# A change to a kernel

A Trainium2 kernel in raw Bass. Each change is traced through the code before it is run; then its result is given, and at the end why.

## The inputs

From the reference program:

~~~python
D_MODEL = 1024
BATCH = 1
SEQ = 256
DEPTH = 2
DEC_BATCH = 8
DEC_SEQ = 4
PAST_LEN = 2048
PAGE_SIZE = 128
W_A = D_MODEL // 2
CONV_A = 3
W_B = D_MODEL // 2
POOL_WINDOWS = (2, 4, 8, 16)
N_POOL_GROUPS = len(POOL_WINDOWS)
POOL_GROUP = W_B // N_POOL_GROUPS
POOL_BUF = max(POOL_WINDOWS) - 1
W_C = D_MODEL
LRU_HEADS = 8
LRU_HEAD_DIM = W_C // LRU_HEADS
CONV_C = 4
LRU_C = 8.0
W_D = D_MODEL // 2
CONV_D = 31
N_BRANCH = 4
IN_A = 3 * W_A
IN_B = W_B
IN_C = 2 * W_C
IN_D = 2 * W_D
IN_G = N_BRANCH * D_MODEL
OFF_B = IN_A
OFF_C = OFF_B + IN_B
OFF_D = OFF_C + IN_C
OFF_G = OFF_D + IN_D
IN_TOTAL = OFF_G + IN_G
PEER_HEADS = 8
N_KEYS = 128
N_EXPERTS = N_KEYS * N_KEYS
KEY_DIM = 128
PEER_TOPK = 16
PEER_BLOCK = 256
EPS = 1e-6
kernel_name = 'hybrid_conv_pool_rglru_conformer_peer_step'
~~~

The reference program's inputs, by name, type and shape:

~~~text
x_prompt: float32 [1, 256, 1024]
x_sample: float32 [8, 4, 1024]
state_conv_a: float32 [2, 8, 2, 512]
state_pool: float32 [2, 8, 15, 512]
state_conv_c: float32 [2, 8, 3, 1024]
state_lru_h: float32 [2, 8, 1024]
state_conv_d: float32 [2, 8, 30, 512]
norm1_g: float32 [2, 1024]
w_in: float32 [2, 1024, 9216]
b_gate: float32 [2, 4096]
conv_a_w: float32 [2, 3, 512]
pool_w: float32 [2, 4, 128, 128]
pool_scale: float32 [2, 512]
conv_c_w: float32 [2, 4, 1024]
conv_c_b: float32 [2, 1024]
lru_wa: float32 [2, 8, 128, 128]
lru_ba: float32 [2, 1024]
lru_wi: float32 [2, 8, 128, 128]
lru_bi: float32 [2, 1024]
lru_lambda: float32 [2, 1024]
conv_d_w: float32 [2, 31, 512]
conv_d_b: float32 [2, 512]
ln_d_g: float32 [2, 512]
ln_d_b: float32 [2, 512]
w_pa: float32 [2, 512, 1024]
w_pb: float32 [2, 512, 1024]
w_pc: float32 [2, 1024, 1024]
w_pd: float32 [2, 512, 1024]
w_out: float32 [2, 1024, 1024]
norm2_g: float32 [2, 1024]
peer_wq: float32 [2, 1024, 2048]
peer_keys: float32 [2, 8, 2, 128, 128]
peer_u: float32 [2, 16384, 1024]
peer_v: float32 [2, 16384, 1024]
final_g: float32 [1024]
~~~

## The kernel

This version passes the check below. Parts that the changes do not touch are left out, as marked.

~~~python
from contextlib import ExitStack
import concourse.bass as bass
from concourse import mybir
F32 = mybir.dt.float32
F32R = mybir.dt.float32r
U32 = mybir.dt.uint32
ALU = mybir.AluOpType
ACT = mybir.ActivationFunctionType
AX = mybir.AxisListType
P = 128
DM = 1024
KC = DM // P
TP, NB, TS = 256, 8, 4
T = TP + NB * TS
DEPTH = 2
EPS = 1e-6
RING = 4
W_A = W_B = W_D = DM // 2
CA = W_A // P
CC = DM // P
CONV = {"a": 3, "c": 4, "d": 31}
POOL_BUF = 15
PAD = {"a": 2, "b": POOL_BUF, "c": 3, "d": 30}
CHUNKS = {"a": CA, "b": CA, "c": CC, "d": CA}
LRU_C = 8.0
HEADS, TOPK, NKEYS = 8, 16, 128
HK = HEADS * TOPK
HC = HEADS * 2
TILES = 3
# ... lines 30 to 38 left out
PCOL = {}
_n = 0
for _name, _w in PARAMS:
    PCOL[_name] = _n
    _n += _w
NPAR = _n
SECTIONS = [("B", 1, (8, 8, 8, 8)), ("C", 4, (8, 8, 8, 8)), ("S", 1, (4, 8, 4, 4)), ("D", 2, (8, 8, 8, 8)),
# ... lines 46 to 50 left out
GROUPS = {name: groups for name, groups, _ in SECTIONS}
# ... lines 52 to 78 left out
class Steps:
    def __init__(self, eng, sem):
        self.eng, self.sem, self.n, self.var = eng, sem, 0, 0
    def did(self, ins):
        ins.then_inc(self.sem, 1)
        self.n += 1
    def settle(self):
        self.eng.wait_ge(self.sem, self.n + self.var)
    def restart(self):
        self.eng.wait_ge(self.sem, self.n)
        self.eng.sem_clear(self.sem)
        self.n = 0
    def loop(self, count, body, per):
        before = self.n
        with self.eng.Fori(0, count) as i:
            self.var = i * per
            body(i)
            assert self.n == before + per, (self.n - before, per)
        self.var = 0
        self.n = before + per * count
def build(nc, w_first, x_in, params_in, final_in, pool_first, ext_in, h0_in, w_in, w_pool, w_lru, w_ab, w_c, w_d, w_out,
          w_q, w_keys, w_u, w_v, x_keep, y_out, ext_out, h_out):
    with ExitStack() as ctx:
        def sem(name):
            return ctx.enter_context(nc.semaphore(name))
        words = 57040
        start = (nc.sbuf_base + 31) // 32 * 32
        ctx.enter_context(nc.sbuf_tensor("arena", [P, words], F32))
# ... lines 107 to 127 left out
        par = keep("par", [NPAR])
# ... lines 129 to 134 left out
        iota16 = keep("iota16", [TOPK])
        iota_tiles = keep("iota_tiles", [P])
        routed = place("routed", NKEYS * T, [TILES, 3, HK])
# ... lines 138 to 157 left out
        d_val, d_gate, cd = over("d_val", "d_val", CA), over("d_gate", "d_gate", CA), over("cd", "cd", CA)
        ua = over("ua", "ua", 3 * CA)
        xconv, yg, rg, ig, aa = (over(n, n, CC) for n in ("xconv", "yg", "rg", "ig", "aa"))
        p_b, y_a = over("p_b", "p_b", CA), over("y_a", "y_a", CA)
        y_b = over("y_b", "p_b", CA)
        wins = [place(f"win{i}", offs["d_gate"] + i * 512, [row("b")])[:, :] for i in range(2)]
        prod_flat = place("prod_flat", offs["prod"], [4 * T])[:, :]
        yb_flat = place("yb_flat", offs["yb_high"], [CA * T])[:, :]
# ... lines 166 to 169 left out
        pair = {"p_b": (over("pb_high", "prod", CA, F32R), over("pb_low", "y_a", CA, F32R)),
# ... lines 171 to 178 left out
        h_last = place("h_last", o_stat + 2 * T, [CC, 1 + NB])
        h0 = place("h0", o_stat + 2 * T + 72, [CC, NB])
        h0a = place("h0a", o_stat + 2 * T + 136, [CC, NB])
        lru = place("lru", o_stat + 2 * T + 200, [8, CC])
# ... lines 183 to 189 left out
        eq = place("eq", o_r + 6144, [HK * TOPK])[:, :]
# ... lines 191 to 198 left out
        posf = place("posf", o_r + 11520, [2, HK])
# ... lines 200 to 203 left out
        bank = [ctx.enter_context(nc.psum_tensor(f"bank{i}", [P, 512], F32)) for i in range(8)]
        first_in, rest_in, par_in = sem("first_in"), sem("rest_in"), sem("par_in")
        x_here = sem("x_here")
        setup_loaded, setup_made = sem("setup_loaded"), sem("setup_made")
        landed = [sem(f"landed{s}") for s in range(RING)]
        gates_free, lru_a = sem("gates_free"), sem("lru_a")
        high_done, low_done = sem("high_done"), sem("low_done")
        half_done = sem("half_done")
        evacuated = sem("evacuated")
        x_raw, x_high, x_saved, x_loaded = (sem(n) for n in ("x_raw", "x_high", "x_saved", "x_loaded"))
        q_low_out = sem("q_low_out")
        q_high_out, c_high_out, c_low_out = (sem(n) for n in ("q_high_out", "c_high_out", "c_low_out"))
        ext_loaded, padded = sem("ext_loaded"), sem("padded")
        squared, sums, rooted, normed = (sem(n) for n in ("squared", "sums", "rooted", "normed"))
        softplus_exp, softplus_arg, softplus_done = sem("softplus_exp"), sem("softplus_arg"), sem("softplus_done")
        d_conv, ln_sum1, ln_centred, ln_squared, ln_sum2, ln_scaled, silu_done = (
# ... lines 220 to 225 stand in the diff
            sem(n) for n in ("scores_done", "scores_out", "selected", "weighed", "gated"))
        turned, turned_out, onehots, spread, spread_out = (
            sem(n) for n in ("turned", "turned_out", "onehots", "spread", "spread_out"))
        odd_onehots, spread_kept, during_gated, tile_gated = (
            sem(n) for n in ("odd_onehots", "spread_kept", "during_gated", "tile_gated"))
        next_high, next_low = sem("next_high"), sem("next_low")
        stored, v_step, route_step = sem("stored"), sem("v_step"), sem("route_step")
        first_sem, last_sem = landed[0], route_step
        def pcol(name, c, n=1):
            return par[:, PCOL[name] + c:PCOL[name] + c + n]
# ... lines 236 to 245 left out
        def by_seq(v):
            return v[:, TP:T].rearrange("p (b t) -> p b t", b=NB)
        def by_seq_all(v):
            return v[:, :, TP:T].rearrange("p c (b t) -> p c b t", b=NB)
        def norm_square(act, c):
            nc.scalar.activation(sq[:, c, :], x[:, c, :], ACT.Square).then_inc(squared, 1)
# ... lines 252 to 263 left out
        def norm_scale(dve, n, gain, split=True):
            for k in range(KC + 1):
                if k < KC:
                    nc.vector.scalar_tensor_tensor(xnf[:, k, :], x[:, k, :], gain[:, k:k + 1], stat[:, 0, :],
                                                   ALU.mult, ALU.mult).then_inc(x_raw, 1)
# ... lines 269 to 282 left out
        def next_low_parts(pool):
            for s in range(2):
                for half in range(2):
                    slot = 2 * s + half
                    pool.wait_ge(next_high, slot + 1)
                    nc.gpsimd.tensor_tensor(w_low[slot][:, :, :], raw[s][:, 4 * half:4 * half + 4, :],
                                            w_high[slot][:, :, :].bitcast(F32), ALU.subtract).then_inc(next_low, 1)
            pool.wait_ge(next_low, 4)
        with nc.Block() as block:
            @block.sync
            def _(sp):
                sp.dma_start(x[:, :, :], x_in.rearrange("p (k t) -> p k t", k=KC)).then_inc(x_here, 16)
                sp.dma_start(par[:, :], params_in[0]).then_inc(par_in, 16)
# ... lines 296 to 339 left out
        with nc.Fori(0, DEPTH) as layer:
            with nc.Block() as block:
                @block.sync
                def _(sp):
# ... lines 344 to 350 left out
                    for s in range(RING):
                        nc.sync.sem_inc(landed[s], 16)
# ... lines 353 to 356 left out
                    sp.dma_start(h0[:, :, :], h0_in[layer]).then_inc(ext_loaded, 16)
# ... lines 358 to 400 left out
                    sp.dma_start(par[:, :], params_in[layer + 1]).then_inc(par_in, 16)
# ... lines 402 to 405 left out
                def _(pool):
# ... lines 407 to 424 left out
                    nc.gpsimd.sem_inc(low_done, 4)
# ... lines 426 to 465 left out
                def _(pe):
                    res = [bank[s][:, 0:T] for s in range(8)]
                    def product(out, high, low, moving, start, stop):
# ... lines 469 to 509 left out
                            tile("C", g, s, res[s], "x")
                    n = 0
                    for s, src in enumerate(("p_b", "xconv", "xconv", "xconv")):
# ... lines 513 to 516 left out
                        for k0, wh, wl, count in halves("S", 0, s):
                            k0 += 4 * (s == 3)
                            for k in range(4):
                                if s > 0 and k % 2 == 0:
                                    pe.wait_ge(c_conv, (k0 + k) // 2 + 1)
                                if n >= 4:
                                    pe.wait_ge(extra_out, n - 3)
# ... lines 524 to 532 left out
                            tile("A", g, s, res[s], "x")
                    def branch_pairs(name, src, g):
                        turn = BRANCHES[name][1]
                        for s in range(0, RING, 2):
                            pe.wait_ge(evacuated, 2 * g + (EVAC[name] + s // 2 - 1))
                            tile(name, g, s, res[s], "x", evac=False)
                            pe.wait_ge(y_ready, turn + 1)
                            pe.wait_ge(gates_free, 2 * g + (KC * turn + s // 2 + 1))
                            tile(name, g, s + 1, res[5 + s], src, evac=False)
                    def branch(name, src):
                        with pe.Fori(0, GROUPS[name]) as g:
                            branch_pairs(name, src, g)
                    def ln_sum(of, signal):
# ... lines 546 to 552 stand in the diff
                    pe.wait_ge(d_conv, 1)
                    ln_sum(cd, ln_sum1)
                    with pe.Fori(1, 3) as g:
                        branch_pairs("XA", "a", g)
                    pe.wait_ge(ln_squared, 1)
                    ln_sum(d_gate, ln_sum2)
                    branch_pairs("XA", "a", 3)
# ... lines 560 to 566 left out
                    pe.wait_ge(y_ready, 3 + CA)
# ... lines 568 to 590 left out
                    for s in range(RING):
                        for _, wh, wl, count in halves("KEYS", 0, s):
                            for tt in range(TILES):
# ... lines 594 to 601 left out
                                last.then_inc(*((scores_done, 1) if tt < TILES - 1 else (half_done, count)))
# ... lines 603 to 684 left out
                def _(act):
                    A = nc.scalar.activation
                    def split(grp, s, width=8):
                        act.wait_ge(landed[s], 16 * grp + 16)
                        for half in range(width // 4):
                            act.wait_ge(half_done, 8 * grp + (2 * s + half - 3))
                            A(w_high[2 * (s % 2) + half][:, :, :], raw[s][:, 4 * half:4 * half + 4, :], ACT.Copy)\
                                .then_inc(high_done, 2 if width == 4 else 1)
                    def ahead(name, g, s, following=(8, 8)):
                        if s < 2:
                            split(group(name, g), s + 2, WIDTH[name][s + 2])
                        else:
                            split(group(name, g) + 1, s - 2, following[s - 2])
                    def step(name, g, s, out, func=ACT.Copy, following=(8, 8), signal=evacuated, **kw):
                        ahead(name, g, s, following)
                        act.wait_ge(half_done, 2 * number(name, g, s) + 2)
                        A(out, bank[s][:, 0:T], func, **kw).then_inc(signal, 1)
                    nc.scalar.sem_inc(high_done, 4)
                    norm_high(act, 0)
                    act.wait_ge(ext_loaded, 16 * 5)
                    def into_ext(m, name, g, s, c):
                        ahead(name, g, s)
                        act.wait_ge(half_done, 2 * number(name, g, s) + 2)
                        A(prompt_of(ext[m], m, c), bank[s][:, 0:TP], ACT.Copy)
# ... lines 709 to 720 stand in the diff
                                 following=(8, 8) if g == 0 else WIDTH["S"][:2])
                    n = 0
                    for s in range(RING):
                        for half in range(WIDTH["S"][s] // 4):
                            for k in range(4):
                                if k < 3:
                                    act.wait_ge(extra_done, n - n // 4 + 1)
                                else:
                                    act.wait_ge(half_done, 2 * number("S", 0, s) + (half + 1 if WIDTH["S"][s] == 8 else 2))
                                src = bank[4 + n % 4][:, 0:T]
                                c = 4 * half + k + 4 * (s == 3)
                                if s == 0:
                                    ins = A(y_b[:, c, :], src, ACT.Identity, scale=pcol("pool_scale", c))
# ... lines 734 to 741 stand in the diff
                    act.wait_ge(extra_out, 20)
# ... lines 743 to 766 stand in the diff
                            act.wait_ge(gates_free, c + (KC * (turn - 1) + 3))
                        step(name, g, s, gates[:, c, :], ACT.Sigmoid, following=following,
                             bias=par[:, bass.ds(c + (PCOL["b_gate"] + KC * number_of), 1)])
                    def branch_group(name, g, following=None):
                        following = following or WIDTH[name][:2]
                        for s in range(0, RING, 2):
                            gate_of(name, g, s, 2 * g + s // 2, following)
                            ahead(name, g, s + 1, following)
                    for name, after in (("XB", "XC"), ("XC", "XA")):
                        with act.Fori(0, GROUPS[name] - 1) as g:
                            branch_group(name, g)
                        branch_group(name, GROUPS[name] - 1, WIDTH[after][:2])
# ... lines 779 to 781 left out
                    A(d_gate, cd, ACT.Square).then_inc(ln_squared, 1)
                    branch_group("XA", 2)
                    branch_group("XA", 3, WIDTH["DG"][:2])
                    act.wait_ge(y_ready, 3)
                    for m in "bcda":
                        act.dma_start(ext_out[m][layer], ext[m][:, :, TP:TP + tail(m)]).then_inc(stored, 16)
                    act.dma_start(h_out[layer], h_last[:, :, :]).then_inc(stored, 16)
# ... lines 789 to 793 left out
                    for s in range(RING):
                        gate_of("DG", 1, s, 4 + s, WIDTH["DP"][:2])
                        if s == 0:
                            act.wait_ge(ln_scaled, 1)
                            for c in range(CA):
                                if c > 1:
                                    act.wait_ge(y_ready, 3 + c - 1)
                                A(bank[4 + 2 * (c % 2)][:, 0:T], cd[:, c, :], ACT.Silu, bias=pcol("ln_b", c),
                                  scale=pcol("ln_g", c)).then_inc(silu_done, 1)
                    def merged_high(c):
                        act.wait_ge(chunk_summed, c + 1)
                        A(m_high[:, c, :], bank[4 + c % RING][:, 0:T], ACT.Copy).then_inc(chunk_high, 1)
# ... lines 806 to 836 left out
                    A(routed[:, :, 2, :], routed[:, :, 2, :], ACT.Exp).then_inc(weighed, 1)
# ... lines 838 to 845 left out
                    for m in range(DURING):
# ... lines 847 to 849 left out
                        for half in range(2):
# ... lines 851 to 853 left out
                            if half == 1:
                                A(acts[:, BEFORE + m, :], bank[s][:, 0:T], ACT.Gelu_apprx_tanh).then_inc(evacuated, 1)
# ... lines 856 to 865 left out
                    def c_split(i, slot):
                        A(c_high[:, slot, :], acts[:, i, :], ACT.Copy).then_inc(c_high_out, 1)
# ... lines 868 to 915 left out
                def _(dve):
                    V = nc.vector
                    steps = Steps(dve, v_step)
                    did, settle = steps.did, steps.settle
                    def conv_tap(m, sums, out, bias):
                        e, n = ext[m], CHUNKS[m]
                        col = PCOL["conv_" + m]
                        def tap(j, last=False):
                            for c in range(n):
                                w = par[:, bass.ds(j * n + (col + c), 1)]
                                pr = e[:, c, bass.ds(j, TP)]
                                if isinstance(j, int) and j == 0:
                                    b = pcol(bias, c) if bias else 0.0
                                    did(V.tensor_scalar(sums[c], pr, w, b, ALU.mult, ALU.add))
                                else:
# ... lines 931 to 960 stand in the diff
                    def split(src, name, signal=None):
                        high, low = pair[name]
                        did(V.tensor_copy(high, src))
                        settle()
                        last = V.tensor_tensor(low, src, high.bitcast(F32), ALU.subtract)
                        if signal is None:
                            did(last)
                        else:
                            last.then_inc(signal, 1)
# ... lines 970 to 975 stand in the diff
                    for c in range(CA):
                        src, dst, valid = ext["b"][:, c, :], wins[0], 0
                        for level in range(c + 1):
                            d = 1 << level
                            valid += d
                            did(V.tensor_tensor(dst[:, valid:row("b")], src[:, valid:row("b")],
                                                src[:, valid - d:row("b") - d], ALU.add))
                            settle()
                            src, dst = dst, wins[1] if dst is wins[0] else wins[0]
                        w = 2 << c
                        a = PAD["b"]
                        win = src[:, a + TP:row("b")].rearrange("p (b w) -> p b w", b=NB)[:, :, a:a + TS]
                        did(V.scalar_tensor_tensor(p_b[:, c, 16:TP], src[:, a + 16:a + TP], 1.0 / w,
                                                   ext["b"][:, c, a + 16:a + TP], ALU.mult, ALU.subtract))
                        did(V.scalar_tensor_tensor(by_seq(p_b[:, c, :]), win, 1.0 / w, samples_of(ext["b"], "b", c),
                                                   ALU.mult, ALU.subtract))
                        did(V.tensor_tensor(p_b[:, c, 0:16], src[:, a:a + 16], first_cnt[:, c, :], ALU.mult))
                        settle()
# ... lines 994 to 1009 stand in the diff
                            did(V.tensor_copy(xc_high[:, c:c + 2, :], xconv[:, c:c + 2, :]))
                        if c > 0:
# ... lines 1012 to 1076 stand in the diff
                        c = 2 * g + s // 2
                        dve.wait_ge(half_done, 2 * number(name, g, s) + 2)
                        dve.wait_ge(evacuated, 2 * g + (EVAC[name] + s // 2 + 1))
                        out = acc[:, c, :] if turn == 0 else bank[s][:, 0:T]
                        V.tensor_tensor(out, bank[4 + s][:, 0:T], gates[:, c, :], ALU.mult).then_inc(gates_free, 1)
                        for j in taps:
                            settle()
                            d_tap(j, isinstance(j, int) and j == CONV["d"] - 1)
                        if turn > 0:
                            dve.wait_ge(gates_free, c + (KC * turn + 3))
                            did(V.tensor_tensor(acc[:, c, :], acc[:, c, :], bank[s][:, 0:T], ALU.add))
                            if not taps:
                                settle()
                    dve.wait_ge(evacuated, EVAC["A"] + 12)
                    a_sums = [bank[1 + c // 2 * 2][:, c % 2 * TP:(c % 2 + 1) * TP] for c in range(CA)]
                    a_tap = conv_tap("a", a_sums, y_a, None)
                    gb, gc, xv = ua[:, 0:CA, :], ua[:, CA:2 * CA, :], ua[:, 2 * CA:3 * CA, :]
                    def a_part(c):
                        if c == 0:
                            did(V.tensor_tensor(prompt_of(ext["a"], "a"), gc[:, :, 0:TP], xv[:, :, 0:TP], ALU.mult))
# ... lines 1097 to 1103 stand in the diff
                        elif c == 5:
                            for i in range(2):
                                did(V.tensor_tensor(y_a[:, 2 * i:2 * i + 2, 0:TP],
                                                    bank[1 + 2 * i][:, :].rearrange("p (c t) -> p c t", c=2),
                                                    gb[:, 2 * i:2 * i + 2, 0:TP], ALU.mult))
                            did(V.tensor_tensor(by_seq_all(y_a), by_seq_all(y_a), by_seq_all(gb), ALU.mult))
# ... lines 1110 to 1126 stand in the diff
                        for s in (1, 3):
                            merge("XA", g, s, [])
                    for s in (1, 3):
                        merge("XA", 0, s, [])
                    dve.wait_ge(ln_sum1, 1)
                    V.scalar_tensor_tensor(cd, bank[4][:, 0:T].unsqueeze(1).to_broadcast([P, CA, T]), -1.0 / W_D, cd, ALU.mult, ALU.add)\
                     .then_inc(ln_centred, 1)
                    before = steps.n
                    with dve.Fori(1, GROUPS["XA"]) as g:
                        steps.var = g * 2 - 2
# ... lines 1137 to 1140 left out
                    V.sem_inc(merges_done, 1)
# ... lines 1142 to 1147 left out
                    for c in range(CA):
# ... lines 1149 to 1152 left out
                        V.tensor_tensor(d_low[:, c, :], silu, d_high[:, c, :].bitcast(F32), ALU.subtract)\
                         .then_inc(y_ready, 1)
                    m_high, m_low = pair["merged"]
                    dve.wait_ge(evacuated, EVAC["DG"] + KC)
                    for c in range(KC + 1):
# ... lines 1158 to 1161 left out
                        if c > 0:
                            dve.wait_ge(chunk_high, c)
                            V.tensor_tensor(m_low[:, c - 1, :], bank[4 + (c - 1) % RING][:, 0:T],
                                            m_high[:, c - 1, :].bitcast(F32), ALU.subtract).then_inc(chunk_merged, 1)
                        if c < KC:
                            settle()
                            V.tensor_tensor(b, b, acc[:, c, :], ALU.add).then_inc(chunk_summed, 1)
                    for g in range(2):
                        for s in range(RING):
                            dve.wait_ge(half_done, 2 * number("OUT", g, s) + 2)
                            c = 4 * g + s
                            V.tensor_tensor(x[:, c, :], x[:, c, :], bank[s][:, 0:T], ALU.add).then_inc(evacuated, 1)
# ... lines 1174 to 1179 left out
                    with dve.Fori(0, 4) as g:
                        for s in range(RING):
                            dve.wait_ge(q_high_out, RING * g + (s + 1))
                            c = 4 * g + s
                            V.tensor_tensor(q_low[:, c, 0:T], bank[s][:, 0:T], q_high[:, c, 0:T].bitcast(F32),
                                            ALU.subtract).then_inc(q_low_out, 1)
                    n = 0
                    for s in range(RING):
                        for tt in range(TILES):
                            if tt < TILES - 1:
                                dve.wait_ge(scores_done, 2 * s + tt + 1)
# ... lines 1191 to 1197 left out
                    did_r, settle_r = routing.did, routing.settle
# ... lines 1199 to 1214 left out
                    def route(tt):
# ... lines 1216 to 1222 left out
                        first = v4[:, :, 0, :].unsqueeze(3).to_broadcast([P, HEADS, TOPK, TOPK])
                        second = v4[:, :, 1, :].unsqueeze(2).to_broadcast([P, HEADS, TOPK, TOPK])
                        did_r(V.tensor_tensor(cand.rearrange("p h (a b) -> p h a b", a=TOPK), first, second, ALU.add))
                        settle_r()
                        for q in range(HEADS // 4):
                            top16(lambda r: cand[:, 4 * q + r, :], lambda r: best[:, 4 * q + r, :],
                                  lambda r: pos[:, 4 * q + r, :])
                        pf = pos[:, :, :].rearrange("p h k -> p (h k)")
                        did_r(V.tensor_scalar(posab[:, 0, :], pf, 4, None, ALU.logical_shift_right))
                        did_r(V.tensor_scalar(posab[:, 1, :], pf, 15, None, ALU.bitwise_and))
                        settle_r()
# ... lines 1234 to 1254 stand in the diff
                    w3 = routed[:, :, 2, :].rearrange("p t (h k) -> p t h k", h=HEADS)
                    d3 = denom[:, :].rearrange("p (t h) -> p t h", t=TILES)
                    did(V.tensor_reduce(d3, w3, AX.X, ALU.add))
                    settle()
                    did(V.reciprocal(denom[:, :], denom[:, :]))
                    settle()
                    V.tensor_tensor(w3, w3, d3.unsqueeze(3).to_broadcast([P, TILES, HEADS, TOPK]), ALU.mult)\
                     .then_inc(gated, 1)
                    dve.wait_ge(turned, 1)
                    for j in range(3):
                        last = V.tensor_copy(selT[:, j, :], bank[4 + j][:, 0:T])
# ... lines 1266 to 1281 left out
                    def weigh(k):
                        a = acts[:, 0:BEFORE, 4 * k:4 * k + 4]
                        V.tensor_tensor(a, a, bank[4 + k % 2][:, :].rearrange("p (t i) -> p i t", t=4)[:, 0:BEFORE, :],
                                        ALU.mult).then_inc(spread_out, 1)
# ... lines 1286 to 1325 left out
                    def result(c):
                        V.tensor_tensor(x[:, c, :], x_back[:, c, :], bank[c][:, 0:T], ALU.add).then_inc(x_ready, 1)
                    for t in range(RING * GROUPS["VC"]):
                        for slot in range(RING):
                            low_activations(4 * t + NKEYS + slot, 4 * t + slot, slot)
                        if t + 1 in VC_SQUARES:
                            if t + 1 == VC_SQUARES[0]:
                                dve.wait_ge(half_done, 2 * number("VB", GROUPS["VB"] - 1, 3) + 2)
# ... lines 1334 to 1430 left out
~~~

## The check

Each version is built for the chip and then run in the instruction-level simulator with its race detector on. The run must end, and the outputs must be finite and agree with the reference within bounds. A version can fail by a data race, a semaphore race, a deadlock, NaN or inf, wrong values, a read of memory that it has not written, or a refusal by the build. The simulator fills memory that was never written with NaN and refuses most reads of bytes that still belong to an earlier tile.

## Change 1, to the kernel above

~~~diff
--- before.py
+++ after.py
@@ -220,6 +220,7 @@
             sem(n) for n in ("d_conv", "ln_sum1", "ln_centred", "ln_squared", "ln_sum2", "ln_scaled", "silu_done"))
         pooled, extra_done, extra_out, c_conv = (sem(n) for n in ("pooled", "extra_done", "extra_out", "c_conv"))
         lru_exp, lru_ratio, lru_root, y_ready = (sem(n) for n in ("lru_exp", "lru_ratio", "lru_root", "y_ready"))
+        ig_ready, scanned = sem("ig_ready"), sem("scanned")
         merges_done, chunk_summed, chunk_high = (sem(n) for n in ("merges_done", "chunk_summed", "chunk_high"))
         chunk_merged, x_ready = sem("chunk_merged"), sem("x_ready")
         scores_done, scores_out, selected, weighed, gated = (
@@ -546,7 +547,7 @@
                         for k in range(CA):
                             last = nc.tensor.matmul(res[4], ones[:, :], of[:, k, :], start=(k == 0), stop=(k == CA - 1))
                         last.then_inc(signal, 1)
-                    pe.wait_ge(extra_out, 20)
+                    pe.wait_ge(y_ready, 2)
                     branch("XB", "b")
                     branch("XC", "c")
                     branch_pairs("XA", "a", 0)
@@ -709,12 +710,12 @@
                         A(samples_of(ext[m], m, c), by_seq(bank[s][:, 0:T]), ACT.Copy).then_inc(evacuated, 1)
                     for s in range(RING):
                         into_ext("b", "B", 0, s, s)
-                    for g in range(2):
-                        for s in range(RING):
-                            into_ext("c", "C", g, s, 4 * g + s)
-                        if g == 0:
+                        if s == 0:
                             act.wait_ge(softplus_arg, 1)
                             A(lru[:, 1, :], lru[:, 0, :], ACT.Exp, scale=-1.0).then_inc(softplus_exp, 1)
+                    for g in range(2):
+                        for s in range(RING):
+                            into_ext("c", "C", g, s, 4 * g + s)
                     for g in range(2):
                         for s in range(RING):
                             step("C", 2 + g, s, yg[:, 4 * g + s, :], ACT.Gelu_apprx_tanh,
@@ -734,8 +735,8 @@
                                 elif s == 1:
                                     ins = A(rg[:, c, :], src, ACT.Sigmoid, bias=pcol("ba", c))
                                 else:
-                                    ins = A(ig[:, c, :], src, ACT.Sigmoid, bias=pcol("bi", c))
-                                ins.then_inc(extra_out, 1)
+                                    ins = A(src, src, ACT.Sigmoid, bias=pcol("bi", c))
+                                ins.then_inc(extra_out if s < 2 else ig_ready, 1)
                                 n += 1
                         ahead("S", 0, s)
                     act.wait_ge(softplus_done, 1)
@@ -743,24 +744,28 @@
                     def tanh_of(c0):
                         for c in (c0, c0 + 1):
                             act.wait_ge(lru_a, c + 1)
-                            last = A(rg[:, c, :], rg[:, c, :], ACT.Tanh, scale=lru[:, 7, c:c + 1])
-                        return last
+                            if c > 1:
+                                act.wait_ge(lru_ratio, c - 1)
+                            A(bank[5 + c % 2 * 2][:, 0:T], aa[:, c, :], ACT.Square)
+                            A(rg[:, c, :], rg[:, c, :], ACT.Tanh, scale=lru[:, 7, c:c + 1]).then_inc(lru_exp, 1)
                     for s in range(RING):
                         step("D", 0, s, d_val[:, s, :])
                         for c in (2 * s, 2 * s + 1):
                             A(aa[:, c, :], rg[:, c, :], ACT.Exp, scale=lru[:, 6, c:c + 1]).then_inc(lru_a, 1)
                         if s > 0:
-                            last = tanh_of(2 * s - 2)
-                    last = tanh_of(CC - 2)
-                    last.then_inc(lru_exp, 1)
+                            tanh_of(2 * s - 2)
+                    tanh_of(CC - 2)
                     for s in range(RING):
                         step("D", 1, s, d_gate[:, s, :], ACT.Sigmoid)
                     for g in range(3):
                         for s in range(RING):
                             step("A", g, s, ua[:, 4 * g + s, :], following=WIDTH["XB"][:2] if g == 2 else (8, 8))
-                            if (g, s) == (0, 3):
-                                act.wait_ge(lru_ratio, 1)
-                                A(rg, rg, ACT.Sqrt).then_inc(lru_root, 1)
+                            c = 4 * g + s
+                            if c < CC:
+                                act.wait_ge(lru_ratio, CC)
+                                if c > 1:
+                                    act.wait_ge(scanned, c - 1)
+                                A(bank[5 + c % 2 * 2][:, 0:T], rg[:, c, :], ACT.Sqrt).then_inc(lru_root, 1)
                     def gate_of(name, g, s, c, following=(8, 8)):
                         number_of, turn = BRANCHES[name]
                         if turn > 0:
@@ -931,30 +936,30 @@
                                     did(V.scalar_tensor_tensor(out[:, c, 0:TP] if last else sums[c], pr, w, sums[c],
                                                                ALU.mult, ALU.add))
                         return tap
-                    def conv_samples(m, out, bias, scratch, spot):
+                    def sample_weights(m, bias, spot):
+                        n, taps = CHUNKS[m], CONV[m]
+                        col = PCOL["conv_" + m]
+                        did(V.tensor_copy(spot[:, 0:taps * n], par[:, col:col + taps * n]))
+                        if bias:
+                            did(V.tensor_copy(spot[:, taps * n:taps * n + n], pcol(bias, 0, n)))
+                        settle()
+                    def conv_samples(m, out, bias, scratch, spot, t0, t1):
                         n, taps = CHUNKS[m], CONV[m]
                         e = ext[m][:, :, PAD[m] + TP:row(m)].rearrange("p c (b w) -> p c b w", b=NB)
-                        col = PCOL["conv_" + m]
                         w, b = spot[:, 0:taps * n], spot[:, taps * n:taps * n + n]
-                        did(V.tensor_copy(w, par[:, col:col + taps * n]))
-                        if bias:
-                            did(V.tensor_copy(b, pcol(bias, 0, n)))
-                        settle()
                         w = w.rearrange("p (j c) -> p c j", c=n).unsqueeze(2).to_broadcast([P, n, NB, taps])
                         size = n * NB * taps
-                        sets = max(1, min(TS, 1152 // size))
-                        product = [scratch[:, i * size:(i + 1) * size].rearrange("p (c b j) -> p c b j", c=n, b=NB)
-                                   for i in range(sets)]
+                        product = {t: scratch[:, (t - t0) * size:(t - t0 + 1) * size]
+                                   .rearrange("p (c b j) -> p c b j", c=n, b=NB) for t in range(t0, t1)}
                         s_out = by_seq_all(out)
-                        for t0 in range(0, TS, sets):
-                            for t in range(t0, t0 + sets):
-                                did(V.tensor_tensor(product[t - t0], e[:, :, :, t:t + taps], w, ALU.mult))
-                            settle()
-                            for t in range(t0, t0 + sets):
-                                did(V.tensor_reduce(s_out[:, :, :, t], product[t - t0], AX.X, ALU.add))
-                            settle()
+                        for t in range(t0, t1):
+                            did(V.tensor_tensor(product[t], e[:, :, :, t:t + taps], w, ALU.mult))
+                        settle()
+                        for t in range(t0, t1):
+                            did(V.tensor_reduce(s_out[:, :, :, t], product[t], AX.X, ALU.add))
+                        settle()
                         if bias:
-                            for t in range(TS):
+                            for t in range(t0, t1):
                                 did(V.tensor_tensor(s_out[:, :, :, t], s_out[:, :, :, t],
                                                     b.unsqueeze(2).to_broadcast([P, n, NB]), ALU.add))
                             settle()
@@ -970,6 +975,32 @@
                     V.sem_inc(gates_free, 2)
                     dve.wait_ge(par_in, 16 * layer + 16)
                     norm_scale(dve, 0, par[:, PCOL["norm1"]:PCOL["norm1"] + KC])
+                    did(V.tensor_scalar(lru[:, 0, :], pcol("lam", 0, CC), -1.0, None, ALU.mult))
+                    settle()
+                    V.tensor_tensor(lru[:, 0, :], lru[:, 0, :], pcol("lam", 0, CC), ALU.max).then_inc(softplus_arg, 1)
+                    dve.wait_ge(softplus_exp, 1)
+                    did(V.tensor_scalar(lru[:, 2, :], lru[:, 1, :], 2.0, None, ALU.add))
+                    settle()
+                    did(V.reciprocal(lru[:, 2, :], lru[:, 2, :]))
+                    settle()
+                    did(V.tensor_tensor(lru[:, 3, :], lru[:, 1, :], lru[:, 2, :], ALU.mult))
+                    settle()
+                    did(V.tensor_tensor(lru[:, 4, :], lru[:, 3, :], lru[:, 3, :], ALU.mult))
+                    settle()
+                    did(V.tensor_scalar(lru[:, 5, :], lru[:, 4, :], 2.0 / 17, 2.0 / 15, ALU.mult, ALU.add))
+                    for k in (13, 11, 9, 7, 5, 3, 1):
+                        settle()
+                        did(V.tensor_tensor(lru[:, 5, :], lru[:, 5, :], lru[:, 4, :], ALU.mult))
+                        settle()
+                        did(V.tensor_scalar(lru[:, 5, :], lru[:, 5, :], 2.0 / k, None, ALU.add))
+                    settle()
+                    did(V.tensor_tensor(lru[:, 5, :], lru[:, 5, :], lru[:, 3, :], ALU.mult))
+                    did(V.tensor_scalar(lru[:, 2, :], pcol("lam", 0, CC), -1.0, 0.0, ALU.mult, ALU.max))
+                    settle()
+                    did(V.tensor_tensor(lru[:, 5, :], lru[:, 5, :], lru[:, 2, :], ALU.add))
+                    settle()
+                    V.tensor_scalar(lru[:, 6, :], lru[:, 5, :], -LRU_C, None, ALU.mult)
+                    V.tensor_scalar(lru[:, 7, :], lru[:, 5, :], LRU_C, None, ALU.mult).then_inc(softplus_done, 1)
                     dve.wait_ge(padded, 1)
                     dve.wait_ge(ext_loaded, 16 * 5)
                     dve.wait_ge(evacuated, EVAC["B"] + 4)
@@ -994,16 +1025,14 @@
                         did(V.tensor_tensor(p_b[:, c, 0:16], p_b[:, c, 0:16], ext["b"][:, c, a:a + 16], ALU.subtract))
                     settle()
                     split(p_b, "p_b", pooled)
-                    did(V.tensor_scalar(lru[:, 0, :], pcol("lam", 0, CC), -1.0, None, ALU.mult))
-                    settle()
-                    V.tensor_tensor(lru[:, 0, :], lru[:, 0, :], pcol("lam", 0, CC), ALU.max).then_inc(softplus_arg, 1)
                     dve.wait_ge(evacuated, EVAC["C"] + 8)
                     c_tap = conv_tap("c", [bank[4 + c // 2][:, c % 2 * TP:(c % 2 + 1) * TP] for c in range(CC)], xconv,
                                      "conv_c_b")
                     for j in range(CONV["c"]):
                         c_tap(j, j == CONV["c"] - 1)
                         settle()
-                    conv_samples("c", xconv, "conv_c_b", yb_flat, bank[4])
+                    sample_weights("c", "conv_c_b", bank[4])
+                    conv_samples("c", xconv, "conv_c_b", yb_flat, bank[4], 0, TS)
                     xc_high, xc_low = pair["xconv"]
                     for c in range(0, CC + 2, 2):
                         if c < CC:
@@ -1012,65 +1041,53 @@
                             dve.wait_ge(v_step, steps.n - (c < CC))
                             V.tensor_tensor(xc_low[:, c - 2:c, :], xconv[:, c - 2:c, :],
                                             xc_high[:, c - 2:c, :].bitcast(F32), ALU.subtract).then_inc(c_conv, 1)
-                    dve.wait_ge(softplus_exp, 1)
-                    did(V.tensor_scalar(lru[:, 2, :], lru[:, 1, :], 2.0, None, ALU.add))
-                    settle()
-                    did(V.reciprocal(lru[:, 2, :], lru[:, 2, :]))
-                    settle()
-                    did(V.tensor_tensor(lru[:, 3, :], lru[:, 1, :], lru[:, 2, :], ALU.mult))
-                    settle()
-                    did(V.tensor_tensor(lru[:, 4, :], lru[:, 3, :], lru[:, 3, :], ALU.mult))
-                    settle()
-                    did(V.tensor_scalar(lru[:, 5, :], lru[:, 4, :], 2.0 / 17, 2.0 / 15, ALU.mult, ALU.add))
-                    for k in (13, 11, 9, 7, 5, 3, 1):
-                        settle()
-                        did(V.tensor_tensor(lru[:, 5, :], lru[:, 5, :], lru[:, 4, :], ALU.mult))
-                        settle()
-                        did(V.tensor_scalar(lru[:, 5, :], lru[:, 5, :], 2.0 / k, None, ALU.add))
-                    settle()
-                    did(V.tensor_tensor(lru[:, 5, :], lru[:, 5, :], lru[:, 3, :], ALU.mult))
-                    did(V.tensor_scalar(lru[:, 2, :], pcol("lam", 0, CC), -1.0, 0.0, ALU.mult, ALU.max))
-                    settle()
-                    did(V.tensor_tensor(lru[:, 5, :], lru[:, 5, :], lru[:, 2, :], ALU.add))
-                    settle()
-                    V.tensor_scalar(lru[:, 6, :], lru[:, 5, :], -LRU_C, None, ALU.mult)
-                    V.tensor_scalar(lru[:, 7, :], lru[:, 5, :], LRU_C, None, ALU.mult).then_inc(softplus_done, 1)
-                    dve.wait_ge(extra_out, 4)
+                    for c in range(CC):
+                        dve.wait_ge(ig_ready, c + 1)
+                        V.tensor_tensor(ig[:, c, :], bank[4 + c % 4][:, 0:T], xconv[:, c, :], ALU.mult).then_inc(extra_out, 1)
                     split(y_b, "b", y_ready)
-                    dve.wait_ge(lru_exp, 1)
-                    did(V.tensor_tensor(ig, ig, xconv, ALU.mult))
-                    settle()
-                    did(V.tensor_tensor(xconv, aa, aa, ALU.mult))
-                    settle()
-                    V.scalar_tensor_tensor(rg, xconv, 1.0, rg, ALU.add, ALU.mult).then_inc(lru_ratio, 1)
+                    def lru_bank(c):
+                        return bank[5 + c % 2 * 2][:, 0:T]
+                    for c in range(CC):
+                        dve.wait_ge(lru_exp, c + 1)
+                        V.scalar_tensor_tensor(rg[:, c, :], lru_bank(c), 1.0, rg[:, c, :], ALU.add, ALU.mult)\
+                         .then_inc(lru_ratio, 1)
+                    did(V.tensor_tensor(h0a[:, :, :], by_seq_all(aa)[:, :, :, 0], h0[:, :, :], ALU.mult))
+                    settle()
+                    did(V.memset(by_seq_all(aa)[:, :, :, 0], 0.0))
+                    did(V.memset(aa[:, :, 0:1], 0.0))
+                    yc_high, yc_low = pair["c"]
+                    for c in range(CC):
+                        state = lru_bank(c)
+                        by_seq_state = by_seq(state)
+                        dve.wait_ge(lru_root, c + 1)
+                        did(V.tensor_tensor(state, state, ig[:, c, :], ALU.mult))
+                        settle()
+                        did(V.tensor_tensor(by_seq_state[:, :, 0], by_seq_state[:, :, 0], h0a[:, c, :], ALU.add))
+                        settle()
+                        did(V.tensor_tensor_scan(state, aa[:, c, :], state, 0.0, ALU.mult, ALU.add))
+                        settle()
+                        did(V.tensor_copy(h_last[:, c, 0:1], state[:, TP - 1:TP]))
+                        did(V.tensor_copy(h_last[:, c, 1:1 + NB], by_seq_state[:, :, TS - 1]))
+                        settle()
+                        did(V.tensor_tensor(state, state, yg[:, c, :], ALU.mult))
+                        settle()
+                        did(V.tensor_copy(yc_high[:, c, :], state))
+                        settle()
+                        V.tensor_tensor(yc_low[:, c, :], state, yc_high[:, c, :].bitcast(F32), ALU.subtract)\
+                         .then_inc(scanned, 1)
+                    dve.wait_ge(scanned, CC)
+                    V.sem_inc(y_ready, 1)
                     dve.wait_ge(evacuated, EVAC["D"] + 8)
                     did(V.tensor_tensor(prompt_of(ext["d"], "d"), d_val[:, :, 0:TP], d_gate[:, :, 0:TP], ALU.mult))
                     did(V.tensor_tensor(samples_of(ext["d"], "d"), by_seq_all(d_val), by_seq_all(d_gate), ALU.mult))
                     settle()
-                    conv_samples("d", cd, "conv_d_b", prod_flat, bank[4])
                     d_tap = conv_tap("d", [bank[4 + c // 2 * 2][:, c % 2 * TP:(c % 2 + 1) * TP] for c in range(CA)], cd,
                                      "conv_d_b")
                     d_tap(0)
-                    dve.wait_ge(lru_root, 1)
-                    did(V.tensor_tensor(ig, ig, rg, ALU.mult))
-                    did(V.tensor_tensor(h0a[:, :, :], by_seq_all(aa)[:, :, :, 0], h0[:, :, :], ALU.mult))
-                    settle()
-                    did(V.tensor_tensor(by_seq_all(ig)[:, :, :, 0], by_seq_all(ig)[:, :, :, 0], h0a[:, :, :], ALU.add))
-                    did(V.memset(by_seq_all(aa)[:, :, :, 0], 0.0))
-                    did(V.memset(aa[:, :, 0:1], 0.0))
-                    settle()
-                    flat = [v.rearrange("p c t -> p (c t)") for v in (xconv, aa, ig)]
-                    did(V.tensor_tensor_scan(flat[0], flat[1], flat[2], 0.0, ALU.mult, ALU.add))
-                    settle()
-                    did(V.tensor_copy(h_last[:, :, 0:1], xconv[:, :, TP - 1:TP]))
-                    did(V.tensor_copy(h_last[:, :, 1:1 + NB], by_seq_all(xconv)[:, :, :, TS - 1]))
-                    did(V.tensor_tensor(rg, xconv, yg, ALU.mult))
-                    settle()
-                    split(rg, "c", y_ready)
                     def d_more(j):
                         settle()
                         d_tap(j + 1)
-                    early = CONV["d"] - 1 - 3 * KC
+                    early = CONV["d"] - 1 - 3 * KC - 2
                     steps.loop(early, d_more, CA)
                     def merge(name, g, s, taps):
                         turn = BRANCHES[name][1]
@@ -1097,7 +1114,8 @@
                             did(V.tensor_tensor(samples_of(ext["a"], "a"), by_seq_all(gc), by_seq_all(xv), ALU.mult))
                             settle()
                         elif c == 1:
-                            conv_samples("a", y_a, None, prod_flat, bank[1])
+                            sample_weights("a", None, bank[1])
+                            conv_samples("a", y_a, None, prod_flat, bank[1], 0, TS)
                         elif c < 5:
                             a_tap(c - 2)
                             settle()
@@ -1110,17 +1128,21 @@
                             settle()
                         elif c == 6:
                             split(y_a, "a", y_ready)
+                    next_tap = early + 1
                     for c in range(KC):
-                        merge("XB", c // 2, 2 * (c % 2) + 1, [early + 1 + c])
+                        n = 1 if c < KC - 2 else 2
+                        merge("XB", c // 2, 2 * (c % 2) + 1, list(range(next_tap, next_tap + n)))
+                        next_tap += n
                         a_part(c)
-                    def late_merges(g):
-                        for s in (1, 3):
-                            j = 4 * g + (early + KC + 1 + s - 1)
-                            merge("XC", g, s, [j, j + 1])
-                    steps.loop(GROUPS["XC"] - 1, late_merges, 2 * (2 * CA + 1))
-                    for s in (1, 3):
-                        j = CONV["d"] - 5 + s
-                        merge("XC", 3, s, [j, j + 1])
+                    spot = bank[3][:, T:T + 32 * CA]
+                    for c in range(KC):
+                        merge("XC", c // 2, 2 * (c % 2) + 1, [next_tap, next_tap + 1])
+                        next_tap += 2
+                        if c == 2:
+                            sample_weights("d", "conv_d_b", spot)
+                        if 2 < c < 3 + TS:
+                            conv_samples("d", cd, "conv_d_b", prod_flat, spot, c - 3, c - 2)
+                    assert next_tap == CONV["d"]
                     settle()
                     V.sem_inc(d_conv, 1)
                     def plain_merges(g):
@@ -1234,21 +1256,32 @@
                         did_r(V.tensor_copy(posf[:, :, :], posab[:, :, :]))
                         settle_r()
                         i4 = idxf[:, :, :].rearrange("p (h c) k -> p h c k", c=2)
-                        e4 = eq.rearrange("p (h k j) -> p h k j", h=HEADS, k=TOPK)
-                        e3 = eq.rearrange("p (s j) -> p s j", j=TOPK)
-                        for c in range(2):
-                            did_r(V.tensor_tensor(e3, posf[:, c, :].unsqueeze(2).to_broadcast([P, HK, TOPK]),
-                                                iota16[:, :].unsqueeze(1).to_broadcast([P, HK, TOPK]), ALU.is_equal))
+                        iota16_here = bank[7][:, 0:TOPK]
+                        for n in range(0, 8, 2):
+                            for q in (n, n + 1):
+                                c, h = q // 4, q % 4 * 2
+                                e3 = bank[4 + q % 2][:, :].rearrange("p (s j) -> p s j", j=TOPK)
+                                did_r(V.tensor_tensor(e3, posf[:, c, h * TOPK:(h + 2) * TOPK].unsqueeze(2)
+                                                      .to_broadcast([P, 2 * TOPK, TOPK]),
+                                                      iota16_here.unsqueeze(1).to_broadcast([P, 2 * TOPK, TOPK]), ALU.is_equal))
                             settle_r()
-                            did_r(V.tensor_tensor(e4, e4, i4[:, :, c, :].unsqueeze(2).to_broadcast([P, HEADS, TOPK, TOPK]),
-                                                ALU.mult))
+                            for q in (n, n + 1):
+                                c, h = q // 4, q % 4 * 2
+                                e4 = bank[4 + q % 2][:, :].rearrange("p (h k j) -> p h k j", h=2, k=TOPK)
+                                did_r(V.tensor_tensor(e4, e4, i4[:, h:h + 2, c, :].unsqueeze(2)
+                                                      .to_broadcast([P, 2, TOPK, TOPK]), ALU.mult))
                             settle_r()
-                            did_r(V.tensor_reduce(routed[:, tt, c, :], e3, AX.X, ALU.add))
+                            for q in (n, n + 1):
+                                c, h = q // 4, q % 4 * 2
+                                e3 = bank[4 + q % 2][:, :].rearrange("p (s j) -> p s j", j=TOPK)
+                                did_r(V.tensor_reduce(routed[:, tt, c, h * TOPK:(h + 2) * TOPK], e3, AX.X, ALU.add))
                             settle_r()
                         V.tensor_tensor(routed[:, tt, 2, :].rearrange("p (h k) -> p h k", h=HEADS), best[:, :, :],
                                         best[:, :, 0:1].to_broadcast([P, HEADS, TOPK]), ALU.subtract)\
                          .then_inc(selected, 1)
                         routing.restart()
+                    did(V.tensor_copy(bank[7][:, 0:TOPK], iota16[:, :]))
+                    settle()
                     with dve.Fori(0, TILES) as tt:
                         route(tt)
                     dve.wait_ge(weighed, 1)
~~~

### Trace

1. Inventory in diff order.
   - Semaphores `ig_ready` and `scanned` are new.
   - PE waits for `y_ready` 2 instead of `extra_out` 20 before XB.
   - ACT's softplus Exp moves to just after B tile 0.
   - The ig sigmoid stays in banks 4 to 7 and raises `ig_ready`.
   - Square and Sqrt go chunk by chunk through banks 5 and 7, with Tanh in place in `rg`.
   - `conv_samples` is split into `sample_weights` and a `t0, t1` range.
   - DVE's softplus polynomial moves before the pool windows.
   - DVE multiplies ig out of PSUM, scans per chunk and writes `pair["c"]` per chunk.
   - The D sample convolution moves into the XC merges, with weights in bank 3.
   - The taps are redistributed.
   - Routing's one-hot goes through banks 4 and 5, with iota in bank 7.

2. Are the new semaphores cleared per layer? They are created after `landed[0]` and before `route_step`, inside the span `first_sem, last_sem = landed[0], route_step`. The clearing lines are left out, but the span covers them.

3. Softplus move. DVE finishes `norm_scale`, writes lru 0, raises `softplus_arg` and waits for `softplus_exp`. ACT reaches the Exp after B tile 0, which needs the normalised x already produced. No later DVE work is needed, so there is no cycle. Every in-place polynomial step has a `settle()` before its reader. `par` is waited for just above. The removed block took its `softplus_exp` wait along with it.

4. Extra products. Widths (4, 8, 4, 4) give n = 0..3 pool, 4..11 rg and 12..19 ig.
   - ACT raises `extra_out` to 12. Chunk c of ig is n = 12+c in bank 4+(12+c)%4 = 4+c%4, which is what DVE reads.
   - DVE's first increment follows `ig_ready` 1, raised by a later ACT instruction than all twelve. ACT's queue is strict FIFO, so the mixed count keeps its order.
   - PE at n=16 waits for 13, which is DVE's first product. At n=19 it waits for 16, the fourth. Bank reuse is therefore ordered after the DVE read.
   - DVE needs only `ig_ready` here, and its convolution is already done. ACT's next bank use follows the unchanged `act.wait_ge(extra_out, 20)`.

5. The removed `dve.wait_ge(extra_out, 4)` guarded `y_b`. DVE now arrives after `ig_ready` 8, which ACT raises after its four y_b writes. That covers the split.

6. ACT's Square and Tanh.
   - c=0 uses bank 5, c=1 bank 7. c=2 waits for `lru_ratio` 1, so DVE has read bank 5. c=7 waits for 6, so chunk 5 in bank 7 is read.
   - `lru_a` c+1 is waited for before Square reads aa. Tanh follows Square on the same queue and carries `lru_exp`.
   - DVE's ratio reads one PSUM and one SBUF tensor, which is legal.
   - ACT's waits need DVE past the ig products and the y_b split, neither of which needs D. No cycle.

7. ACT's Sqrt. A(g,s) gives c = 0..7, with `lru_ratio` 8 waited for first, so banks 5 and 7 hold no unread squares. c=2 waits for `scanned` 1, c=7 for 6. DVE raises `scanned` on the last read of the bank.
   - DVE waits for `lru_root` c+1. ACT supplies it after A tiles, which PE makes before its `y_ready` wait. Does PE's new wait close a loop? A tiles use `res[s]` in banks 0 to 3 and come before XB, so DVE can finish all eight chunks.

8. Scan values. h0a is taken from aa's first sample column and settled, then both start columns are zeroed. The settle after the first state product covers the memsets before the scan. Each chunk starts with coefficient 0, like the old flat scan. h0a is added to the first sample column, then settled. The last states are copied before the multiply by yg. Every DVE operation has at most one tensor input in PSUM, and its outputs there are fp32.

9. `y_ready`: the y_b split gives 1. `dve.wait_ge(scanned, CC)` precedes `V.sem_inc`, giving 2 only after real completion. XB writes `res[5]` and `res[7]`, the lru banks, and `pe.wait_ge(y_ready, 2)` orders that.

10. `pair["c"]` is now written chunk by chunk while later aa, ig and yg chunks are live, and before d_val and d_gate are consumed. Its offsets are in lines left out. A same-chunk alias of aa, ig or yg is harmless, since chunk c of each is already spent. An alias with d_val or d_gate would break. Nothing printed shows one.

11. Taps. `early` = 30-24-2 = 4. Tap 0, then loop taps 1..4, `next_tap` 5. XB takes six ones and two twos: 10, to 15. XC takes 16, to 31, and the assertion holds. Tap 30 is the second of XC c=7 and takes the `last` form, writing cd. The sums sit in banks 4 and 6, which XB and XC leave alone. For XC c, `gates_free` is 2+8+c+1 = c+11, equal to c+(8+3).

12. D samples. `spot` is bank 3 columns 288..415: 124 weights plus 4 biases, within 512. XC merges write bank 3 columns 0..287, from DVE itself. PE writes 0, 2, 5 and 7 in this stage, and ACT evacuates even s, so bank 3 has no second engine. The a sums that filled bank 3 were consumed in XB c=5. Weights are made at c=2, and samples 0..3 at c=3..6, each settled. Product size is 4·8·31 = 992 words, under 1152. The c case needs 4·256 = 1024 and a needs 4·96 = 384, the same sets as before. `settle()` then precedes `d_conv`.

13. One question remains there: `prod_flat` is now written after `split(y_a, "a", y_ready)`, while XA later reads `pair["a"]`. If that pair lay on "prod", XA would be wrong. Its placement is left out. Printed, only pb_high lies on "prod", and the pool products finished long before.

14. Routing. For q = 0..7, c = q//4 and h = 0, 2, 4, 6, so each pair of heads fills 2·16·16 = 512 columns in bank 4 or 5. Equality, multiply and reduce are separated by `settle_r()`, and the next n reuses the banks only after it. Each operation has one PSUM input. The bank 7 iota copy follows DVE's own score loop, which waits for all twelve scores, and is settled. Activation tiles printed for this stage use `bank[s]`. The turned results into banks 4 to 6 come after the weights. PE's banks in the left-out lines cannot be checked.

15. Weighing: bank handoffs, counts and operand rules close on printed lines. The riskiest new access is the shared bank 5/7 pipeline, closed by `act.wait_ge(scanned, c - 1)` and `pe.wait_ge(y_ready, 2)`. The remaining risk is overlay placement of `pair["c"]` and `pair["a"]`, which would give a race or wrong values. The forecast is a pass.

Verdict before the run: it passes the check (chance of passing: 71 in 100).

### Result

The version passed the check. It also gave the right result on a Trainium2 chip.

## Why change 1 passed

A near version failed with a data race:

~~~text
PsumBankConflict: PSUM bank conflict (core 0): Activation WRITE(bank5) and the earlier DVE READ(bank5) both use PSUM bank 5, partitions 0-31, and nothing orders them: the earlier instruction is DVE instruction #142 and engine Activation is only synchronized with DVE instructions through #141.
[cut]
~~~

From that version to this one:

~~~diff
--- before.py
+++ after.py
@@ -763,5 +763,5 @@
                             c = 4 * g + s
                             if c < CC:
-                                act.wait_ge(lru_ratio, c + 1)
+                                act.wait_ge(lru_ratio, CC)
                                 if c > 1:
                                     act.wait_ge(scanned, c - 1)
~~~

The tightest place is the hand-over of banks 5 and 7 from squares to square roots. ACT puts the squares of chunks 0, 2, 4 and 6 in bank 5, and DVE reads each into `rg`. The last Tanh group waits, for c = 7, until `lru_ratio` is 6, so ACT knows only that chunks 0 to 5 are read. The Sqrt of chunk 0 then overwrites bank 5, while chunk 6's square may still be under read. `act.wait_ge(lru_ratio, CC)` asks for all eight reads first, and chunk 6's is the seventh.

The near version waited for `c + 1`, which is 1 at c = 0 and adds nothing to the 6 already known. Its message fits: ACT WRITE of bank 5 against DVE READ #142, with ACT ordered only through #141. #141 is likely the ratio of chunk 5 and #142 that of chunk 6; the message gives only ids. Later reuse is held by `act.wait_ge(scanned, c - 1)`.

The deciding rule, from the PSUM page and the message, is that accesses by two engines to one bank and quadrant must be ordered. The page adds that an overlap on the chip raises an error and can corrupt data; the near version was not run there.

The trace in hindsight. The forecast was right. Step 7 decided it: "with `lru_ratio` 8 waited for first, so banks 5 and 7 hold no unread squares". Step 6 supplies the other half, that the last Tanh wait reaches only 6. Step 15 names the same shared banks but quotes the `scanned` and `y_ready` waits instead of the `lru_ratio` one.

Steps 2, 10, 13 and 14 rested partly on left-out lines: the clearing, the places of `pair["c"]` and `pair["a"]`, and PE's banks during routing. The pass and the right result on the chip settle these doubts for this version and these inputs, without showing the placements.

To carry over. When a PSUM bank pair passes from one chunked ACT-to-DVE pipeline to a second one, check that the first write of the second waits for the last read of the first in that bank, not for the read with its own chunk number.
